# A change to a kernel

A Trainium2 kernel in Tile. Each change is traced through the code before it is run; then its result is given, and at the end why.

## The inputs

From the reference program:

~~~python
D_MODEL = 1024
BATCH = 1
SEQ = 512
DEPTH = 1
MIX_WIDTH = D_MODEL
CONV_WIDTH = MIX_WIDTH // 2
CONV_GROUPS = 8
CONV_K = 3
RET_WIDTH = MIX_WIDTH - CONV_WIDTH
RET_HEADS = 4
RET_HEAD_DIM = RET_WIDTH // RET_HEADS
RET_CHUNK = 128
ROPE_BASE = 10000.0
D_FF = 4 * D_MODEL
NORM_EPS = 1e-6
IN_COLS = 3 * CONV_WIDTH + 4 * RET_WIDTH
HEAD_DIM = 64
N_FOX_HEADS = 8
N_DSA_HEADS = 8
N_IDX_HEADS = 4
IDX_DIM = 64
TOPK_MAX = 256
Q_BLOCK = 128
N_BUCKETS = 32
MAX_DISTANCE = 128
D_FF_2 = 4 * D_MODEL
EPS = 1e-6
FOX_W = N_FOX_HEADS * HEAD_DIM
DSA_W = N_DSA_HEADS * HEAD_DIM
SPLIT_SIZES = [
    FOX_W, FOX_W, FOX_W,
    N_FOX_HEADS,
    DSA_W, DSA_W, DSA_W,
    N_IDX_HEADS * IDX_DIM,
    IDX_DIM,
    N_IDX_HEADS,
    D_MODEL, D_MODEL,
]
D_IN = int(sum(SPLIT_SIZES))
SPLIT_POINTS = [int(v) for v in np.cumsum(SPLIT_SIZES)[:-1]]
_drawn_inputs = setup_inputs
def setup_inputs(seed=0):
    out = dict(first_inputs(seed))
    for name, value in second_inputs(seed + 1).items():
        if name != "x":
            out[name + "_2"] = value
    return out
def setup_inputs(seed=0):
    import zlib
    import numpy as np
    out = dict(_drawn_inputs(seed))
    spreads = {}
    factors = {'ret_norm_g': 2.887,
     'g_norm1_2': 5.156,
     'b_forget_2': 7.234,
     'g_norm2_2': 3.928,
     'g_final_2': 2.906}
    for name, (base, spread) in spreads.items():
        noise = np.random.default_rng([zlib.crc32(name.encode()), seed]).standard_normal(out[name].shape)
        drawn = base * np.exp(spread * noise) if base else spread * noise
        out[name] = __import__('jax').numpy.asarray(drawn.astype(out[name].dtype))
    for name, factor in factors.items():
        out[name] = (out[name] * factor).astype(out[name].dtype)
    return out
~~~

## The kernel

This version passes the check below. Parts that the changes do not touch are left out, as marked.

~~~python
import numpy as np
import concourse.bass as bass
from concourse import mybir
F32 = mybir.dt.float32
F32R = mybir.dt.float32r
AF = mybir.ActivationFunctionType
OP = mybir.AluOpType
AX = mybir.AxisListType
S = 512
D = 1024
NT = S // 128
KT = D // 128
EPS = 1e-6
NEG = -1.0e30
LOWEST = -3.0e38
N_OUT = (1, S, D)
VECS = [("norm1_g", 8), ("conv_w", 12), ("conv_norm_g", 4), ("norm2_g", 8), ("final_norm_g", 8),
        ("g_norm1_2", 8), ("g_norm2_2", 8), ("b_ada_2", 48)]
VOFF, _o = {}, 0
for _n, _c in VECS:
    VOFF[_n] = _o
    _o += _c
NV = _o
def weight_groups():
    g = []
    def full(key, w, c0, n, r0=0):
        for j in range(n):
            g.append(((key, j), w, r0, 8, c0 + 256 * j, 256))
    full("rq", "w_in", 1536, 2)
# ... lines 30 to 36 left out
    for up, down in (((0, 1), 0), ((2,), 1), ((3,), 2), ((), 3)):
        for c in up:
            full("up%d" % c, "w_up", 1024 * c, 4)
        full("dn%d" % down, "w_down", 0, 4, 1024 * down)
    full("qi", "w_in_2", 3080, 1)
    for j in range(2):
# ... lines 43 to 55 left out
    for up, down in (((0, 1), 0), ((2,), 1), ((3,), 2), ((), 3)):
        for c in up:
            full("m%d" % c, "w_mlp1_2", 1024 * c, 4)
        for hf in range(2):
            for kk in range(2):
                g.append((("o%d" % down, 2 * hf + kk), "w_mlp2_2", 1024 * down + 512 * kk, 4, 512 * hf, 512))
    return g
GROUPS = weight_groups()
GIDX = {k[0]: j for j, k in enumerate(GROUPS)}
# ... lines 65 to 111 left out
def dap(ap, off, dims):
    return bass.AP(tensor=ap.tensor, offset=ap.offset + off, ap=dims)
class Kern:
    def __init__(self, nc, tc, I, out, dbg=None):
        self.nc, self.tc, self.I, self.out, self.dbg = nc, tc, I, out, dbg
        self.gdma, self.gsplit = {}, {}
        self.y, self.qkv, self.gates = {}, {}, {}
        self.pend = self.wait = None
    def S8(self, shape, dt=F32, name="s8t"):
        return self.s8.tile(shape, dt, tag="s8", name=name)
    def act(self, nk, dt, name):
        aps = []
        for t0 in range(0, nk, 4):
            t = self.S8([128, min(4, nk - t0), S], dt, name)
            aps += [t[:, j, :] for j in range(min(4, nk - t0))]
        return aps
    def W5(self, name, dt=F32, n=S):
        return self.wk.tile([128, n], dt, tag="w5", name=name)
    def X4(self, name, n=D):
        return self.wk.tile([128, n], F32, tag="x4", bufs=3, name=name)
    def P(self, tag, name):
        return self.ps.tile([128, S], F32, tag=tag, bufs={"M": 3, "A": 2, "B": 2, "C": 1}[tag], name=name)
    def small(self, n, name):
        return self.sm.tile([128, n], F32, tag="sm", name=name)
    def dump(self, name, aps):
        if self.dbg is None or name not in self.dbg:
            return
        for j, ap in enumerate(aps):
            self.nc.gpsimd.dma_start(self.dbg[name][j], ap if ap.dtype == F32 else ap.bitcast(F32))
    def col(self, name, j=0, n=1):
        o = VOFF[name] + j
        return self.V[:, o:o + n]
    def wdma(self, j):
        if j >= len(GROUPS) or j in self.gdma:
            return
        nk, ncol = GROUPS[j][3], GROUPS[j][5]
        if GROUPS[j][0] == ("qi", 0):
            raw = self.S8([128, nk, ncol], F32, "raw")
        else:
            raw = self.wp.tile([128, nk, ncol], F32, tag="raw", bufs=2, name="raw")
        self.nc.sync.dma_start(raw, self.I["wts"][j].rearrange("p (k c) -> p k c", k=nk))
        self.gdma[j] = raw
    def wsplit(self, j, part, parts=2, by_k=False):
        if j >= len(GROUPS):
            return
        nc = self.nc
        self.wdma(j)
        raw = self.gdma[j]
        nk, ncol = GROUPS[j][3], GROUPS[j][5]
        if j not in self.gsplit:
            if GROUPS[j][0] in (("qi", 0), ("m0", 0)):
                hi, lo = (self.S8([128, nk, ncol], F32R, "wqi") for _ in range(2))
            else:
                hi = self.wp.tile([128, nk, ncol], F32R, tag="whi", bufs=2, name="whi")
                lo = self.wp.tile([128, nk, ncol], F32R, tag="wlo", bufs=2, name="wlo")
            self.gsplit[j] = (hi, lo, set())
        hi, lo, done = self.gsplit[j]
        if part in done:
            return
        done.add(part)
        if by_k:
            ks = slice(part * nk // parts, (part + 1) * nk // parts)
            a, b, c = raw[:, ks, :], hi[:, ks, :], lo[:, ks, :]
        else:
            cs = slice(part * ncol // parts, (part + 1) * ncol // parts)
            a, b, c = raw[:, :, cs], hi[:, :, cs], lo[:, :, cs]
        nc.scalar.activation(b, a, AF.Copy)
        nc.vector.tensor_tensor(c, a, b.bitcast(F32), op=OP.subtract)
    def group(self, key):
        j = GIDX[key]
        for p in range(2):
            if j not in self.gsplit or len(self.gsplit[j][2]) < 2:
                self.wsplit(j, p)
        self.wdma(j + 1)
        return self.gsplit[j][0], self.gsplit[j][1]
    def mm3(self, ps, lh, ll, rh, rl, start, stop):
        mm = self.nc.tensor.matmul
        mm(ps, lh, rh, start=start, stop=False)
        mm(ps, lh, rl, start=False, stop=False)
        mm(ps, ll, rh, start=False, stop=stop)
    def tiles_T(self, cols, xh, xl, ts=slice(0, S), ks=None, part=(True, True), pss=None):
        nk = cols[0][0].shape[1]
        ks = list(range(nk)) if ks is None else ks
        n = ts.stop - ts.start
        if pss is None:
            pss = [self.P("M" if j < 3 else "C", "mmps")[:, :n] for j in range(len(cols))]
        for k in ks:
            for ps, (hi, lo, m) in zip(pss, cols):
                cs = slice(m * 128, (m + 1) * 128)
                self.mm3(ps, hi[:, k, cs], lo[:, k, cs], xh[k][:, ts], xl[k][:, ts],
                         part[0] and k == ks[0], part[1] and k == ks[-1])
        return pss
    def tile_N(self, ps, hi, lo, i, xh, xl, k0=0, nk=8, start=True, stop=True):
        mm = self.nc.tensor.matmul
        ts = slice(i * 128, (i + 1) * 128)
        for k in range(nk):
            mm(ps, xh[k0 + k][:, ts], hi[:, k, :], start=start and k == 0, stop=False)
            mm(ps, xl[k0 + k][:, ts], hi[:, k, :], start=False, stop=False)
            mm(ps, xh[k0 + k][:, ts], lo[:, k, :], start=False, stop=stop and k == nk - 1)
    def units_T(self, key, xh, xl, evac, m0=0):
        j = GIDX[key]
        nm = GROUPS[j][5] // 128
        def make(m):
            def mm():
                hi, lo = self.group(key)
                ps, = self.tiles_T([(hi, lo, m)], xh, xl)
                return lambda: evac(m0 + m, ps)
            return mm, [(j + 1, p) for p in range(2) if m == p * (nm // 2)], nm == 4
        return [make(m) for m in range(nm)]
    def units_N(self, key, xh, xl, evac):
        j = GIDX[key]
        def make(b):
            def mm():
                hi, lo = self.group(key)
                ps = self.P("M", "mmps")
                for t in range(2):
                    self.tile_N(ps[:, 256 * t:256 * t + 256], hi, lo, 2 * b + t, xh, xl)
                return lambda: evac(b, ps)
            return mm, [(j + 1, b)], False
        return [make(b) for b in range(2)]
    def later(self, f=None):
        if self.wait:
            self.wait()
        self.wait = f
    def flush(self):
        if self.pend:
            self.pend()
            self.pend = None
    def unit(self, u, front=None, fill=None, chain=None):
        if front:
            front()
        ev = u[0]()
# ... lines 244 to 255 left out
        self.pend = ev
    def rstd(self, dst, ss, n, width, bias=EPS):
        ms = self.small(width, "ms")
        if isinstance(bias, float):
            self.nc.vector.tensor_scalar(ms, ss, 1.0 / n, bias, op0=OP.mult, op1=OP.add)
        else:
            self.nc.vector.scalar_tensor_tensor(ms, ss, 1.0 / n, bias, op0=OP.mult, op1=OP.add)
        self.nc.gpsimd.tensor_tensor(dst, ms, self.mhalf[:, :width], op=OP.pow)
    def colsum(self, ps1, sq, i):
        self.nc.tensor.matmul(ps1, sq[:, i * 128:(i + 1) * 128], self.ones[:, 0:1], start=True, stop=True)
    def hilo(self, hi, lo, src, scale=None):
        nc = self.nc
        if scale is None:
            nc.scalar.activation(hi, src, AF.Copy)
            nc.vector.tensor_tensor(lo, src, hi.bitcast(F32), op=OP.subtract)
        else:
            nc.scalar.mul(hi, src, scale)
            nc.vector.scalar_tensor_tensor(lo, src, scale, hi.bitcast(F32), op0=OP.mult, op1=OP.subtract)
    def bcast_cols(self, cols, tag, name):
        ps = self.P(tag, name)
        for i in range(cols.shape[1]):
            self.nc.tensor.transpose(ps[:, i * 128:(i + 1) * 128], cols[:, i:i + 1].to_broadcast([128, 128]),
                                     self.ident)
        return ps[:, :128 * cols.shape[1]]
    def norm_apply(self, items):
        nc = self.nc
        last = None
        for hi, lo, src, g, rB, shift in items:
            t = self.W5("na")[:, :src.shape[1]]
            nc.vector.scalar_tensor_tensor(t, src, g, rB, op0=OP.mult, op1=OP.mult)
            nc.scalar.activation(hi, t, AF.Identity, bias=shift)
            if last:
                last()
            last = lambda t=t, hi=hi, lo=lo, shift=shift: nc.vector.scalar_tensor_tensor(
                lo, t, shift, hi.bitcast(F32), op0=OP.add, op1=OP.subtract)
        last()
    def start(self):
        nc, I, cp = self.nc, self.I, self.cp
        self.ones = cp.tile([128, 128], F32, name="ones")
        nc.vector.memset(self.ones, 1.0)
        self.mhalf = cp.tile([128, 16], F32, name="mhalf")
        nc.vector.memset(self.mhalf, -0.5)
        warm = self.small(1, "warm")
        nc.scalar.activation(warm, self.ones[:, 0:1], AF.Tanh)
        C = cp.tile([128, NV + 258], F32, name="C")
        nc.gpsimd.dma_start(C, I["consts"])
        self.V, self.ident = C[:, :NV], C[:, NV:NV + 128]
        self.mask, self.ind = C[:, NV + 128:NV + 256], C[:, NV + 256:NV + 258]
        self.ht = [self.S8([128, 4, S], F32, "hT") for _ in range(2)]
        self.h = [self.ht[k // 4][:, k % 4, :] for k in range(KT)]
        raw = self.wp.tile([128, 8, 256], F32, tag="raw", bufs=2, name="raw")
        w0 = I["wts"][0].rearrange("p (k c) -> p k c", k=8)
        for q in range(4):
            ks = slice(2 * q, 2 * q + 2)
            nc.sync.dma_start(self.ht[q // 2][:, 2 * (q % 2):2 * (q % 2) + 2, :], I["x_t"][:, ks, :])
            nc.sync.dma_start(raw[:, ks, :], w0[:, ks, :])
        self.gdma[0] = raw
        self.wdma(1)
        self.rope = self.S8([128, 2, S], F32, "rope")
        nc.gpsimd.dma_start(self.rope, I["k_rope"].rearrange("p (a s) -> p a s", a=2))
        ssq = self.W5("ssq1")
        uh, ul = self.act(KT, F32R, "uh"), self.act(KT, F32R, "ul")
        self.uh, self.ul = uh, ul
        pss = [self.P("M", "mmps") for _ in range(2)]
        for k in range(KT):
            if k % 2 == 0:
                self.wsplit(0, k // 2, 4, by_k=True)
                hi, lo = self.gsplit[0][:2]
            self.hilo(uh[k], ul[k], self.h[k], self.col("norm1_g", k))
            self.tiles_T([(hi, lo, 0), (hi, lo, 1)], uh, ul, ks=[k], part=(k == 0, k == 7), pss=pss)
            if k == 0:
                nc.scalar.activation(ssq, self.h[k], AF.Square)
            else:
                sq = self.W5("sq1")
                nc.scalar.activation(sq, self.h[k], AF.Square)
                nc.vector.tensor_tensor(ssq, sq, ssq, op=OP.add)
        for p in range(2):
            self.wsplit(1, p)
        self.wdma(2)
        self.ssq1 = ssq
        self.rs = cp.tile([128, 4], F32, name="rs1")
        self.rsh = cp.tile([128, 4], F32, name="rsh1")
        return pss
    def stats1(self):
        nc = self.nc
        ps = self.P("B", "st1")
        for i in range(NT):
            self.colsum(ps[:, i:i + 1], self.ssq1, i)
        self.rstd(self.rs, ps[:, 0:4], D, 4)
        nc.vector.tensor_scalar(self.rsh, self.rs, 0.5, None, op0=OP.mult)
    def spread_rstd1(self):
        nc = self.nc
        pb = self.bcast_cols(self.rs, "A", "rB")
        self.rB, self.rBB = self.W5("rB"), self.W5("rBB")
        for a in range(2):
            nc.vector.tensor_tensor(self.rope[:, a, :], pb, self.rope[:, a, :], op=OP.mult)
        nc.scalar.copy(self.rB, pb)
        nc.vector.tensor_tensor(self.rBB, self.rB, self.rB, op=OP.mult)
    def l1_inproj(self, pss0):
        nc = self.nc
        cosT, sinT = self.rope[:, 0, :], self.rope[:, 1, :]
        self.rq, self.rk = self.act(4, F32, "rq"), self.act(4, F32, "rk")
        self.rv = self.S8([128, NT, S], F32, "rv")
        self.G = self.S8([128, NT, S], F32, "G")
        self.yh, self.yl = self.act(8, F32R, "yh"), self.act(8, F32R, "yl")
        self.dec = self.S8([128, 4, S], F32, "dec")
        prod, cv = {}, {}
        rg = {}
        def late_loads():
            nc.gpsimd.dma_start(self.dec, self.I["k_dec"].rearrange("p (h s) -> p h s", h=4))
            rg["b"] = self.W5("rgb")
            nc.gpsimd.dma_start(rg["b"], dap(self.I["ret_norm_g"], 0, [[0, 128], [1, S]]))
        def ev_rope(dst):
            def ev(m, ps):
                t1, t2 = self.W5("rp1"), self.W5("rp2")
                nc.vector.tensor_tensor(t1, ps, cosT, op=OP.mult)
                nc.vector.tensor_tensor(t2[0:64], ps[64:128], sinT[0:64], op=OP.mult)
                nc.vector.tensor_tensor(t2[64:128], ps[0:64], sinT[64:128], op=OP.mult)
                nc.vector.tensor_tensor(dst[m], t1, t2, op=OP.add)
            return ev
        def ev_v(g):
            def ev(b, ps):
                for t in range(2):
                    i = 2 * b + t
                    nc.scalar.mul(self.rv[:, i, g * 256:(g + 1) * 256], ps[:, 256 * t:256 * t + 256],
                                  self.rs[:, i:i + 1])
            return ev
        def ev_g(g):
            def ev(b, ps):
                cs = slice(g * 256, (g + 1) * 256)
                for t in range(2):
                    i = 2 * b + t
                    p = ps[:, 256 * t:256 * t + 256]
                    w = self.W5("th", n=256)
                    nc.scalar.activation(w, p, AF.Tanh, scale=self.rsh[:, i:i + 1])
                    nc.vector.scalar_tensor_tensor(w, w, 1.0, p, op0=OP.add, op1=OP.mult)
                    nc.vector.scalar_tensor_tensor(self.G[:, i, cs], w, self.rsh[:, i:i + 1], rg["b"][:, cs],
                                                   op0=OP.mult, op1=OP.mult)
            return ev
        def ev_cc(j, ps):
            t = self.W5("cp", n=S + 2)
            nc.vector.memset(t[:, 0:2], 0.0)
            nc.vector.tensor_tensor(t[:, 2:], ps, self.rBB, op=OP.mult)
            prod[j] = t
        def ev_ch(j, ps):
            t = prod.pop(j)
            nc.vector.tensor_tensor(t[:, 2:], ps, t[:, 2:], op=OP.mult)
            c = self.W5("cv")
            nc.vector.tensor_scalar(c, t[:, 0:S], self.col("conv_w", j), None, op0=OP.mult)
            nc.vector.scalar_tensor_tensor(c, t[:, 1:S + 1], self.col("conv_w", 4 + j), c, op0=OP.mult, op1=OP.add)
            nc.vector.scalar_tensor_tensor(c, t[:, 2:S + 2], self.col("conv_w", 8 + j), c, op0=OP.mult, op1=OP.add)
            nc.vector.tensor_tensor(c, c, self.rB, op=OP.mult)
            cv[j] = c
        csq = {}
        def ev_cb(j, ps):
            y = cv[j]
            nc.vector.tensor_tensor(y, ps, y, op=OP.mult)
            csq[j] = self.W5("csq")
            nc.scalar.activation(csq[j], y, AF.Square)
# ... lines 415 to 475 left out
        for key, ev in (("rv", ev_v), ("rg", ev_g)):
# ... lines 477 to 482 left out
        def plan(g, *slots):
            for n in slots:
                side.setdefault(n, []).append(lambda: next(g))
# ... lines 486 to 490 left out
        hi, lo = self.group(("rq", 1))
# ... lines 492 to 495 left out
        self.tiles_T([(hi, lo, 0)], self.uh, self.ul, ks=[4, 5, 6, 7], part=(False, True), pss=q2)
# ... lines 497 to 508 left out
    def ada_start(self):
        self.cB = self.X4("cB")
        self.nc.gpsimd.dma_start(self.cB, dap(self.I["c_2"], 0, [[0, 128], [1, D]]))
        self.adac = self.cp.tile([128, 48], F32, name="adacc")
        self.adaj = 0
        self.adaw = {}
    def ada_load(self, j):
        if j < 48:
            self.adaw[j] = self.X4("adaw")
            self.nc.gpsimd.dma_start(self.adaw[j], self.I["w_ada_t"][j])
    def ada_step(self):
# ... lines 520 to 525 left out
        self.nc.vector.scalar_tensor_tensor(w, w, 1.0, self.cB, op0=OP.mult, op1=OP.mult,
                                            accum_out=self.adac[:, j:j + 1])
        self.ada_load(j + 1)
        self.adaj += 1
        if self.adaj == 48:
            self.ada_end()
    def ada_end(self):
        nc = self.nc
        self.ada = self.cp.tile([128, 48], F32, name="ada")
        nc.vector.tensor_tensor(self.ada, self.adac, self.col("b_ada_2", 0, 48), op=OP.add)
        self.cg1 = self.cp.tile([128, 8], F32, name="cg1")
        nc.vector.scalar_tensor_tensor(self.cg1, self.ada[:, 8:16], 1.0, self.col("g_norm1_2", 0, 8),
                                       op0=OP.add, op1=OP.mult)
        nc.vector.tensor_tensor(self.cg1, self.cg1, self.col("final_norm_g", 0, 8), op=OP.mult)
        self.cg2 = self.cp.tile([128, 8], F32, name="cg2")
        nc.vector.scalar_tensor_tensor(self.cg2, self.ada[:, 32:40], 1.0, self.col("g_norm2_2", 0, 8),
                                       op0=OP.add, op1=OP.mult)
        self.gh = self.cp.tile([128, 8], F32, name="gh")
        nc.vector.tensor_scalar(self.gh, self.ada[:, 16:24], 0.5, None, op0=OP.mult)
        self.dump("ada", [self.ada])
    def l1_outproj(self, tails):
        nc = self.nc
        self.u2h, self.u2l = self.act(KT, F32R, "u2h"), self.act(KT, F32R, "u2l")
        self.ssq = self.W5("ssq")
        def ev(m, ps):
            h = self.h[m]
            nc.vector.tensor_tensor(h, ps, h, op=OP.add)
            self.hilo(self.u2h[m], self.u2l[m], h, self.col("norm2_g", m))
            if m == 0:
                nc.scalar.activation(self.ssq, h, AF.Square)
            else:
                sq = self.W5("sq")
                nc.scalar.activation(sq, h, AF.Square)
                nc.vector.tensor_tensor(self.ssq, sq, self.ssq, op=OP.add)
        g0, g1 = self.group(("wo", 0)), None
        j1 = GIDX["wo", 1]
        early = [0, 1, 4, 5, 6, 7]
        c0 = [(g0[0], g0[1], m) for m in range(2)]
        p0 = self.tiles_T(c0, self.yh, self.yl, ks=early[:3], part=(True, False))
        for g in tails:
            next(g)
        self.tiles_T(c0, self.yh, self.yl, ks=early[3:], part=(False, False), pss=p0)
        for p in range(2):
            self.wsplit(j1, p)
        g1 = self.group(("wo", 1))
        c1 = [(g1[0], g1[1], m) for m in range(2)]
        p1 = [self.P("M", "mmps"), self.P("C", "mmps")]
        self.tiles_T(c1, self.yh, self.yl, ks=early[:1], part=(True, False), pss=p1)
        for g in tails:
            next(g)
        self.tiles_T(c1, self.yh, self.yl, ks=early[1:], part=(False, False), pss=p1)
        self.tiles_T(c0, self.yh, self.yl, ks=[2, 3], part=(False, True), pss=p0)
        for p in range(2):
            self.wsplit(j1 + 1, p)
        for m in range(2):
            ev(m, p0[m])
        self.tiles_T(c1, self.yh, self.yl, ks=[2, 3], part=(False, True), pss=p1)
        self.pend = lambda: [ev(2 + m, p1[m]) for m in range(2)]
        for g in (2, 3):
            for u in self.units_T(("wo", g), self.yh, self.yl, ev, 2 * g):
                self.unit(u)
        self.dump("yT", self.yh)
    def l1_rstd2(self):
        nc = self.nc
        self.r2B = self.W5("r2B")
        ps = self.P("A", "r2ps")
        nc.tensor.matmul(ps, self.ones, self.ssq, start=True, stop=True)
        t = self.W5("r2t")
        nc.vector.tensor_scalar(t, ps, 1.0 / D, EPS, op0=OP.mult, op1=OP.add)
        nc.vector.reciprocal(self.r2B, t)
    def up_evac(self, hh, hl, by=None):
        nc = self.nc
        def ev(m, ps, ts=slice(0, S)):
            r = self.W5("relu")[:, :ts.stop - ts.start]
            if by is None:
                nc.scalar.activation(r, ps, AF.Relu)
                nc.vector.tensor_tensor(r, r, r, op=OP.mult)
            else:
                nc.vector.scalar_tensor_tensor(r, ps, 0.0, by, op0=OP.max, op1=OP.mult)
                nc.vector.scalar_tensor_tensor(r, ps, 0.0, r, op0=OP.max, op1=OP.mult)
            nc.scalar.activation(hh[m][:, ts], r, AF.Copy)
            nc.vector.tensor_tensor(hl[m][:, ts], r, hh[m].bitcast(F32)[:, ts], op=OP.subtract)
        return ev
    def mlp_up(self, key, c, uh, ul, store, skip=0, by=None):
        if c not in store:
            store[c] = (self.act(8, F32R, "hdh"), self.act(8, F32R, "hdl"))
        ev = self.up_evac(*store[c], by=by)
        return [u for g in range(skip, 4) for u in self.units_T((key % c, g), uh, ul, ev, 2 * g)]
    def l1_down(self, c, store, acc):
        nc = self.nc
        hh, hl = store[c]
        def ev(m, ps, ts=slice(0, S)):
            h = self.h[m]
            if c == 0:
                nc.scalar.copy(acc[m], ps)
            elif c == 1:
                nc.vector.tensor_tensor(acc[m], ps, acc[m], op=OP.add)
            elif c == 2:
                nc.vector.tensor_tensor(acc[m], ps, acc[m], op=OP.add)
                nc.vector.tensor_tensor(acc[m], acc[m], self.r2B, op=OP.mult)
                nc.vector.tensor_tensor(h, acc[m], h, op=OP.add)
            else:
                nc.vector.tensor_tensor(h, ps, h, op=OP.add)
                self.squares(m, h)
# ... lines 630 to 633 left out
    def squares(self, m, h):
        nc = self.nc
        t = self.X4("sqn").rearrange("p (w c) -> p w c", w=2) if m else None
        d = t if m else self.sqs
        nc.scalar.activation(d[:, 0], h, AF.Square)
        nc.scalar.activation(d[:, 1], h, AF.Square, scale=self.col("final_norm_g", m))
        if m:
            self.later(lambda: nc.vector.tensor_tensor(self.sqs, t, self.sqs, op=OP.add))
# ... lines 642 to 644 left out
        acc = self.act(KT, F32, "acc")
        g = self.group(("up0", 0))
        store[0] = (self.act(8, F32R, "hdh"), self.act(8, F32R, "hdl"))
        pss = self.tiles_T([(g[0], g[1], 0), (g[0], g[1], 1)], self.u2h, self.u2l, ks=[0, 1, 2, 3], part=(True, False))
# ... lines 649 to 651 left out
        self.tiles_T([(g[0], g[1], 0), (g[0], g[1], 1)], self.u2h, self.u2l, ks=[4, 5, 6, 7], part=(False, True),
                     pss=pss)
        ev = self.up_evac(*store[0])
# ... lines 655 to 657 left out
        dn = lambda c: self.l1_down(c, store, acc)
# ... lines 659 to 674 left out
    def boundary(self):
        nc = self.nc
        uh, ul = self.act(KT, F32R, "vh"), self.act(KT, F32R, "vl")
        self.uh, self.ul = uh, ul
        hh, hl = self.hd3
        TS = [slice(0, 256), slice(256, 512)]
        fg = self.col("final_norm_g", 0, 8)
        pss, r1, rf, pb = {}, {}, {}, {}
        def mm(m, th):
            hi, lo = self.gsplit[GIDX["dn3", m // 2]][:2]
            if th == 0:
                pss[m] = self.P("M" if m < 7 else "C", "mmps")
            self.tiles_T([(hi, lo, m % 2)], hh, hl, TS[th], pss=[pss[m][:, TS[th]]])
        def ev(m, th):
            ts = TS[th]
            sq = self.W5("sqh").rearrange("p (w c) -> p w c", w=2)
            h = self.h[m][:, ts]
            nc.vector.tensor_tensor(h, pss[m][:, ts], h, op=OP.add)
            nc.scalar.activation(sq[:, 0], h, AF.Square)
            nc.scalar.activation(sq[:, 1], h, AF.Square, scale=fg[:, m:m + 1])
            self.later(lambda: nc.vector.tensor_tensor(self.sqs[:, :, ts], sq, self.sqs[:, :, ts], op=OP.add))
        def stats(th):
            ps = self.P("A", "bst")
            for w in range(2):
                for i in range(2):
                    self.colsum(ps[:, 2 * w + i:2 * w + i + 1], self.sqs[:, w], 2 * th + i)
            em = self.small(2, "em")
            rf[th] = self.cp.tile([128, 2], F32, name="rf%d" % th)
            r1[th] = self.small(2, "r1")
            nc.vector.tensor_scalar(em, ps[:, 0:2], EPS / D, EPS * EPS, op0=OP.mult, op1=OP.add)
            self.rstd(r1[th], ps[:, 2:4], D, 2, bias=em)
            self.rstd(rf[th], ps[:, 0:2], D, 2)
        def spread(th):
            pb[th] = self.bcast_cols(r1[th], "B", "r1B")
        def apply(th, ks):
            ts = TS[th]
            self.norm_apply([(uh[k][:, ts], ul[k][:, ts], self.h[k][:, ts], self.cg1[:, k:k + 1], pb[th],
                              self.ada[:, k:k + 1]) for k in ks])
        def split(key):
            for p in range(2):
                self.wsplit(GIDX[key], p)
# ... lines 716 to 745 left out
        self.kk, self.sf = self.W5("kk"), self.W5("sf")
        def first_evac(th, pss):
            nc.scalar.copy(self.sf[:, TS[th]], pss[0])
            for m in range(2):
                nc.scalar.copy(self.qi[:, m, TS[th]], pss[1 + m])
        p0 = self.tiles_T(cols, uh, ul, TS[0], ks=[0, 1, 2, 3], part=(True, False))
        stats(1)
        self.tiles_T(cols, uh, ul, TS[0], ks=[4, 5, 6, 7], part=(False, True), pss=p0)
# ... lines 754 to 756 left out
        p1 = self.tiles_T(cols, uh, ul, TS[1], pss=[self.P(t, "mmps")[:, :256] for t in "CAB"])
        split(("qf", 0))
        def rest():
            first_evac(1, p1)
            nc.vector.tensor_copy(self.kk[0:64], self.sf[0:64])
            nc.vector.tensor_copy(self.kk[64:128], self.sf[0:64])
# ... lines 763 to 779 left out
    def l2_small_load(self):
        nc = self.nc
        t = self.S8([128, 2, 8, 128], F32R, "shi")
        self.shi, self.slo = t[:, 0], t[:, 1]
        r = self.X4("sraw").rearrange("p (k c) -> p k c", k=8)
        nc.gpsimd.dma_start(r, self.I["wsmall"])
        nc.scalar.activation(self.shi, r, AF.Copy)
        nc.vector.tensor_tensor(self.slo, r, self.shi.bitcast(F32), op=OP.subtract)
    def l2_forget(self):
        nc, I = self.nc, self.I
        sf = self.sf
        bf = self.bf
        R = slice(96, 104)
# ... lines 793 to 809 left out
        self.wi = self.l2.tile([128, NT, 4], F32, tag="wi", name="wi")
# ... lines 811 to 815 left out
        self.Ft = self.l2.tile([128, NT, 8], F32, tag="Ft", name="Ft")
        nc.vector.tensor_copy(self.Ft, pF.rearrange("p (i c) -> p i c", i=NT)[:, :, 96:104])
        yield
    def bias_load(self):
        nc, I = self.nc, self.I
        self.rb = self.l2.tile([32, 8], F32, tag="rb", name="rb")
        nc.gpsimd.dma_start(self.rb, I["rel_bias_2"])
        self.oh = self.X4("oh", n=640)
        nc.gpsimd.dma_start(self.oh[0:32], I["k_onehot"])
        self.bf = self.l2.tile([128, 1], F32, tag="bf", name="bf")
        nc.gpsimd.dma_start(self.bf[96:104], dap(I["b_forget_2"], 0, [[1, 8], [1, 1]]))
    def bias_table(self):
        nc = self.nc
        t = self.X4("rbt", n=640)
        for c0, n in ((0, 512), (512, 128)):
            p = self.P("A", "rbp")
            nc.tensor.matmul(p[0:8, :n], self.rb, self.oh[0:32, c0:c0 + n], start=True, stop=True)
            nc.vector.tensor_copy(t[0:8, c0:c0 + n], p[0:8, :n])
        nc.gpsimd.dma_start(self.bd, t[0:8])
    def l2_select(self):
        nc = self.nc
        self.sel = self.S8([128, 3, S], F32, "sel")
        for i in (3, 2, 1):
            W = 128 * (i + 1)
            isc = self.W5("isc")
            for hd in range(4):
                R = slice(64 * (hd % 2), 64 * (hd % 2) + 64)
# ... lines 843 to 856 left out
            for r in range(16):
                m8 = self.sm.tile([128, 8], F32, tag="m8", bufs=2, name="m8")
# ... lines 859 to 872 left out
        def evq(m, ps):
            nc.scalar.mul(q[m], ps, 0.125)
        def evk(m, ps):
            nc.scalar.copy(k[m], ps)
        def evv(g):
            return lambda b, ps: nc.scalar.copy(v[:, 2 * b:2 * b + 2, g * 256:(g + 1) * 256],
                                                ps.rearrange("p (t c) -> p t c", t=2))
# ... lines 880 to 886 left out
    def gate_units(self, kind):
        g = self.gates[kind] = self.act(KT, F32, "g" + kind)
        ev = lambda m, ps: self.nc.scalar.activation(g[m], ps, AF.Tanh, scale=0.5)
        return [u for j in range(4) for u in self.units_T(("g" + kind, j), self.uh, self.ul, ev, 2 * j)]
    def yacts(self, kind):
        self.y[kind] = (self.act(4, F32R, "y%sh" % kind), self.act(4, F32R, "y%sl" % kind))
# ... lines 893 to 898 left out
        def ev_bf(m, ps):
            g = self.gates["f"][m]
            nc.vector.scalar_tensor_tensor(g, g, 1.0, ps, op0=OP.add, op1=OP.mult)
# ... lines 902 to 916 left out
            def front(n=n, tick=tick):
                if n in (1, 4):
                    step(fg, 1)
                if tick:
                    at.front()
# ... lines 922 to 944 left out
        def ev(m, ps):
            t = self.W5("br")
            nc.vector.scalar_tensor_tensor(t, self.gates["d"][m], 1.0, ps, op0=OP.add, op1=OP.mult)
            nc.vector.tensor_tensor(t, t, self.gates["f"][m], op=OP.add)
            self.hilo(self.mh[m], self.ml[m], t)
# ... lines 950 to 955 left out
    def l2_wout(self):
        nc = self.nc
        self.sqc = self.W5("sqc")
        TS = [slice(0, 256), slice(256, 512)]
        pss, r, pb = {}, {}, {}
        def ev(m, ps):
            x = self.x2[m]
            nc.vector.scalar_tensor_tensor(x, ps, self.gh[:, m:m + 1], x, op0=OP.mult, op1=OP.add)
            if m == 0:
                nc.scalar.activation(self.sqc, x, AF.Square)
            else:
                s = self.W5("sq2")
                nc.scalar.activation(s, x, AF.Square)
                self.later(lambda: nc.vector.tensor_tensor(self.sqc, s, self.sqc, op=OP.add))
        def evh(m, th):
            ts = TS[th]
            x = self.x2[m][:, ts]
            q = self.W5("sqh")[:, :256]
            nc.vector.scalar_tensor_tensor(x, pss[m][:, ts], self.gh[:, m:m + 1], x, op0=OP.mult, op1=OP.add)
            nc.scalar.activation(q, x, AF.Square)
            self.later(lambda: nc.vector.tensor_tensor(self.sqc[:, ts], q, self.sqc[:, ts], op=OP.add))
        def mm(m, th):
            hi, lo = self.gsplit[GIDX["wo2", m // 2]][:2]
            if th == 0:
                pss[m] = self.P("M" if m < 7 else "C", "mmps")
            self.tiles_T([(hi, lo, m % 2)], self.mh, self.ml, TS[th], pss=[pss[m][:, TS[th]]])
        def stats(th):
            ps = self.P("A", "nst")
            for i in range(2):
                self.colsum(ps[:, i:i + 1], self.sqc, 2 * th + i)
            r[th] = self.small(2, "r22")
            self.rstd(r[th], ps[:, 0:2], D, 2)
        def spread(th):
            pb[th] = self.bcast_cols(r[th], "B", "r2Bp")
        def apply(th, ks):
            ts = TS[th]
            self.norm_apply([(uh[k][:, ts], ul[k][:, ts], self.x2[k][:, ts], self.cg2[:, k:k + 1], pb[th],
                              self.ada[:, 24 + k:25 + k]) for k in ks])
        def split(key):
            for p in range(2):
                self.wsplit(GIDX[key], p)
# ... lines 997 to 1001 left out
        self.tiles_T(cols, self.mh, self.ml, ks=[4, 5, 6, 7], part=(False, True), pss=p0)
# ... lines 1003 to 1005 left out
        uh, ul = self.act(KT, F32R, "wh"), self.act(KT, F32R, "wl")
        self.uh, self.ul = uh, ul
# ... lines 1008 to 1041 left out
        split(("m0", 1))
        q1 = self.gsplit[GIDX["m0", 1]]
        c1 = [(q1[0], q1[1], m) for m in range(2)]
        self.tiles_T(c0, uh, ul, TS[0], ks=[5, 6, 7], part=(False, True), pss=pa)
        spread(1)
        apply(1, range(KT))
        pc = self.tiles_T(c1, uh, ul, TS[0], pss=[self.P(t, "mmps")[:, :256] for t in "MC"])
        for m in range(2):
            upv(m, pa[m], TS[0])
        pb_ = self.tiles_T(c0, uh, ul, TS[1])
        self.wdma(GIDX["m0", 2])
        for m in range(2):
            upv(2 + m, pc[m], TS[0])
        split(("m0", 2))
        for m in range(2):
            upv(m, pb_[m], TS[1])
        pd = self.tiles_T(c1, uh, ul, TS[1], pss=[self.P(t, "mmps")[:, :256] for t in "MC"])
        self.pend = lambda: [upv(2 + m, pd[m], TS[1]) for m in range(2)]
        self.dump("x2", self.x2)
        return store
    def x2_natural(self):
        nc = self.nc
        self.x2n = [self.S8([128, 2, D], F32, "x2n") for _ in range(2)]
        for i in range(NT):
            for hf in range(2):
                ps = self.P("AB"[hf], "x2T")
                for j in range(4):
                    nc.tensor.transpose(ps[:, j * 128:(j + 1) * 128], self.x2[4 * hf + j][:, i * 128:(i + 1) * 128],
                                        self.ident)
                nc.scalar.copy(self.x2n[i // 2][:, i % 2, hf * 512:(hf + 1) * 512], ps)
            yield
        self.gB = self.S8([128, 2, D], F32, "gB")
        nc.gpsimd.dma_start(self.gB[:, 1, :], dap(self.I["g_final_2"], 0, [[0, 128], [1, D]]))
        for hf in range(2):
            nc.scalar.copy(self.gB[:, 0, hf * 512:(hf + 1) * 512],
                           self.bcast_cols(self.ada[:, 40 + 4 * hf:44 + 4 * hf], "AB"[hf], "g2p"))
        yield
    def l2_down(self, c, store):
        nc = self.nc
        hh, hl = store[c]
        last = c == 3
        if last:
            self.ssf = self.small(8, "ssf")
        units = []
        for hf in range(2):
            cs = slice(hf * 512, (hf + 1) * 512)
            pss = {}
            def make(kk, i, hf=hf, cs=cs, pss=pss):
                key = ("o%d" % c, 2 * hf + kk)
                def ev():
                    if kk == 0:
                        return
                    t = self.W5("dt")
                    x = self.x2n[i // 2][:, i % 2, cs]
                    nc.vector.tensor_tensor(t, pss[i], self.gB[:, 0, cs], op=OP.mult)
                    nc.vector.tensor_tensor(x, t, x, op=OP.add)
                    if last:
                        nc.scalar.activation(t, x, AF.Square, accum_out=self.ssf[:, 2 * i + hf:2 * i + hf + 1])
                        if hf == 0:
                            nc.vector.tensor_tensor(x, x, self.gB[:, 1, cs], op=OP.mult)
                        else:
                            self.finish(i)
                def mm():
                    hi, lo = self.group(key)
                    if kk == 0:
                        pss[i] = self.P("A" if i < 2 else "B", "dn")
                    self.tile_N(pss[i], hi, lo, i, hh, hl, 4 * kk, 4, start=(kk == 0), stop=(kk == 1))
                    return ev
                return mm, [(GIDX[key] + 1, i // 2)] if i % 2 == 0 else [], True
            units += [make(kk, i) for kk in range(2) for i in range(NT)]
        return units
    def finish(self, i):
        nc = self.nc
        r, s1 = self.small(1, "fr"), self.small(1, "fs")
        nc.vector.tensor_tensor(s1, self.ssf[:, 2 * i:2 * i + 1], self.ssf[:, 2 * i + 1:2 * i + 2], op=OP.add)
        self.rstd(r, s1, D, 1)
        of = self.out.rearrange("b s d -> (b s) d")
        x0, x1 = (self.x2n[i // 2][:, i % 2, hf * 512:(hf + 1) * 512] for hf in range(2))
        nc.vector.scalar_tensor_tensor(x1, x1, r, self.gB[:, 1, 512:], op0=OP.mult, op1=OP.mult)
        nc.sync.dma_start(of[i * 128:(i + 1) * 128, 512:], x1)
        nc.scalar.mul(x0, x0, r)
        nc.sync.dma_start(of[i * 128:(i + 1) * 128, :512], x0)
    def l2_mlp(self, store):
        up = lambda c, **k: self.mlp_up("m%d", c, self.uh, self.ul, store, **k)
        dn = lambda c: self.l2_down(c, store)
        xn = self.x2_natural()
        for n, f in enumerate((lambda: up(0, skip=2), lambda: up(1), lambda: dn(0), lambda: up(2), lambda: dn(1),
                               lambda: up(3), lambda: dn(2), lambda: dn(3))):
            for j, u in enumerate(f()):
                if n == 0 and j < 4:
                    next(xn)
                if n == 1 and j == 0:
                    next(xn)
                self.unit(u)
        self.flush()
    def build(self, upto=99):
        tc = self.tc
        from contextlib import ExitStack
        with ExitStack() as st:
            P = lambda name, bufs, **kw: st.enter_context(tc.tile_pool(name=name, bufs=bufs, **kw))
# ... lines 1142 to 1144 left out
            self.wk = P("work", 7)
            self.sm = P("small", 8)
            self.l2 = P("l2", 1)
            dr = P("dram", 1, space=bass.MemoryType.DRAM)
            self.x1d = [dr.tile([128, S], F32, name="x1d%d" % k) for k in range(KT)]
            self.fd = dr.tile([8, S], F32, name="fd")
            self.bd = dr.tile([8, 640], F32, name="bd")
# ... lines 1152 to 1168 left out
class Attention:
    def __init__(self, K):
        self.K, self.nc = K, K.nc
        self.ticks = [(kind, h, ii) for kind in "fd" for h in range(8) for ii in ((3, 0), (2, 1))]
        self.n = 0
        self.lg, self.bh, self.PT, self.qk = {}, {}, {}, {}
        self.pv_at, self.yev = {}, None
    def done(self):
        return self.n > len(self.ticks) + 1
    def bias(self, t):
        if t >= len(self.ticks) or t % 2:
            return
        kind, h, _ = self.ticks[t]
        bh = self.K.W5("bh")
        if kind == "f":
            self.nc.sync.dma_start(bh, dap(self.K.fd, h * S, [[0, 128], [1, S]]))
        else:
            self.nc.sync.dma_start(bh, dap(self.K.bd, h * 640, [[1, 128], [1, S]]))
        self.bh[t // 2] = bh
    def prep(self, t):
# ... lines 1189 to 1196 left out
        for i in ii:
            W = 128 * (i + 1)
# ... lines 1199 to 1206 left out
    def front(self):
# ... lines 1208 to 1210 left out
        if n < len(self.ticks):
            kind, h, ii = self.ticks[n]
            q, k, _ = K.qkv[kind]
            R = slice(64 * (h % 2), 64 * (h % 2) + 64)
            self.qk[n] = []
            for i in ii:
                W = 128 * (i + 1)
# ... lines 1218 to 1249 left out
    def chain_a(self):
        nc, K, n = self.nc, self.K, self.n
        self.bias(n + 2)
        parts = []
        if n < len(self.ticks):
            lg = self.lg[n]
            o = 0
            for i, ps in zip(self.ticks[n][2], self.qk.pop(n)):
                W = 128 * (i + 1)
                st = K.sm.tile([128, 4], F32, tag="st", bufs=6, name="st")
                parts.append((lg[:, o:o + W], ps[:, :W], st))
                o += W
        for d, ps, st in parts:
# ... lines 1263 to 1265 left out
        for d, ps, st in parts:
            nc.scalar.activation(d, d, AF.Exp, bias=st[:, 1:2], accum_out=st[:, 2:3])
        self.parts = parts
    def chain_b(self):
        nc, K, n, parts = self.nc, self.K, self.n, self.parts
        for j, (dst, src) in enumerate(self.tev):
            (nc.scalar.copy if j == 0 else nc.vector.tensor_copy)(dst, src)
        if self.yev:
            self.yev()
            self.yev = None
        for d, ps, st in parts:
            nc.vector.reciprocal(st[:, 3:4], st[:, 2:3])
            nc.vector.tensor_scalar(d, d, st[:, 3:4], None, op0=OP.mult)
        self.prep(n + 1)
        self.n += 1
_INS = ["x", "norm1_g", "w_in", "conv_w", "conv_norm_g", "ret_norm_g", "w_out", "norm2_g", "w_up", "w_down",
        "final_norm_g", "c_2", "w_ada_2", "b_ada_2", "g_norm1_2", "w_in_2", "b_forget_2", "rel_bias_2",
        "w_branch_fox_2", "w_branch_dsa_2", "w_out_2", "g_norm2_2", "w_mlp1_2", "w_mlp2_2", "g_final_2"]
def kernel(**inputs):
# ... lines 1285 to 1289 left out
    I = {n: nc.dram_tensor(n, a.shape, mybir.dt.from_np(a.dtype), kind="ExternalInput").ap()
         for n, a in arrays.items()}
    out = nc.dram_tensor("out_0", N_OUT, F32, kind="ExternalOutput").ap()
# ... lines 1293 to 1297 left out
~~~

## The check

Each version is built for the chip and then run in the instruction-level simulator with its race detector on. The run must end, and the outputs must be finite and agree with the reference within bounds. A version can fail by a data race, a semaphore race, a deadlock, NaN or inf, wrong values, a read of memory that it has not written, or a refusal by the build. The simulator fills memory that was never written with NaN and refuses most reads of bytes that still belong to an earlier tile. Tile gives a tile its slot at its first write; tiles of one tag take their slots in the order in which the code first writes them, while other ready work may be reordered; a deadlock over slots is found when the kernel is built.

## Change 1, to the kernel above

~~~diff
--- before.py
+++ after.py
@@ -14,6 +14,7 @@
 NEG = -1.0e30
 LOWEST = -3.0e38
 N_OUT = (1, S, D)
+LAG = 3
 VECS = [("norm1_g", 8), ("conv_w", 12), ("conv_norm_g", 4), ("norm2_g", 8), ("final_norm_g", 8),
         ("g_norm1_2", 8), ("g_norm2_2", 8), ("b_ada_2", 48)]
 VOFF, _o = {}, 0
@@ -305,10 +306,9 @@
         self.h = [self.ht[k // 4][:, k % 4, :] for k in range(KT)]
         raw = self.wp.tile([128, 8, 256], F32, tag="raw", bufs=2, name="raw")
         w0 = I["wts"][0].rearrange("p (k c) -> p k c", k=8)
-        for q in range(4):
-            ks = slice(2 * q, 2 * q + 2)
-            nc.sync.dma_start(self.ht[q // 2][:, 2 * (q % 2):2 * (q % 2) + 2, :], I["x_t"][:, ks, :])
-            nc.sync.dma_start(raw[:, ks, :], w0[:, ks, :])
+        for a, b in ((0, 1), (1, 2), (2, 4), (4, 6), (6, 8)):
+            nc.sync.dma_start(raw[:, a:b, :], w0[:, a:b, :])
+            nc.sync.dma_start(self.ht[a // 4][:, a % 4:a % 4 + b - a, :], I["x_t"][:, a:b, :])
         self.gdma[0] = raw
         self.wdma(1)
         self.rope = self.S8([128, 2, S], F32, "rope")
@@ -317,18 +317,26 @@
         uh, ul = self.act(KT, F32R, "uh"), self.act(KT, F32R, "ul")
         self.uh, self.ul = uh, ul
         pss = [self.P("M", "mmps") for _ in range(2)]
-        for k in range(KT):
-            if k % 2 == 0:
-                self.wsplit(0, k // 2, 4, by_k=True)
-                hi, lo = self.gsplit[0][:2]
-            self.hilo(uh[k], ul[k], self.h[k], self.col("norm1_g", k))
-            self.tiles_T([(hi, lo, 0), (hi, lo, 1)], uh, ul, ks=[k], part=(k == 0, k == 7), pss=pss)
+        def square(k):
             if k == 0:
                 nc.scalar.activation(ssq, self.h[k], AF.Square)
             else:
                 sq = self.W5("sq1")
                 nc.scalar.activation(sq, self.h[k], AF.Square)
-                nc.vector.tensor_tensor(ssq, sq, ssq, op=OP.add)
+                self.later(lambda: nc.vector.tensor_tensor(ssq, sq, ssq, op=OP.add))
+        for k in range(KT):
+            if k < 2:
+                self.wsplit(0, k, 8, by_k=True)
+            elif k % 2 == 0:
+                self.wsplit(0, k // 2, 4, by_k=True)
+            hi, lo = self.gsplit[0][:2]
+            self.hilo(uh[k], ul[k], self.h[k], self.col("norm1_g", k))
+            self.tiles_T([(hi, lo, 0), (hi, lo, 1)], uh, ul, ks=[k], part=(k == 0, k == 7), pss=pss)
+            if k >= LAG:
+                square(k - LAG)
+        for k in range(KT - LAG, KT):
+            square(k)
+        self.later()
         for p in range(2):
             self.wsplit(1, p)
         self.wdma(2)
@@ -562,24 +570,24 @@
         early = [0, 1, 4, 5, 6, 7]
         c0 = [(g0[0], g0[1], m) for m in range(2)]
         p0 = self.tiles_T(c0, self.yh, self.yl, ks=early[:3], part=(True, False))
+        for p in range(2):
+            self.wsplit(j1, p)
         for g in tails:
             next(g)
         self.tiles_T(c0, self.yh, self.yl, ks=early[3:], part=(False, False), pss=p0)
-        for p in range(2):
-            self.wsplit(j1, p)
         g1 = self.group(("wo", 1))
         c1 = [(g1[0], g1[1], m) for m in range(2)]
         p1 = [self.P("M", "mmps"), self.P("C", "mmps")]
-        self.tiles_T(c1, self.yh, self.yl, ks=early[:1], part=(True, False), pss=p1)
+        self.tiles_T(c1, self.yh, self.yl, ks=early[:2], part=(True, False), pss=p1)
         for g in tails:
             next(g)
-        self.tiles_T(c1, self.yh, self.yl, ks=early[1:], part=(False, False), pss=p1)
+        self.tiles_T(c1, self.yh, self.yl, ks=early[2:4], part=(False, False), pss=p1)
         self.tiles_T(c0, self.yh, self.yl, ks=[2, 3], part=(False, True), pss=p0)
         for p in range(2):
             self.wsplit(j1 + 1, p)
         for m in range(2):
             ev(m, p0[m])
-        self.tiles_T(c1, self.yh, self.yl, ks=[2, 3], part=(False, True), pss=p1)
+        self.tiles_T(c1, self.yh, self.yl, ks=early[4:] + [2, 3], part=(False, True), pss=p1)
         self.pend = lambda: [ev(2 + m, p1[m]) for m in range(2)]
         for g in (2, 3):
             for u in self.units_T(("wo", g), self.yh, self.yl, ev, 2 * g):
@@ -1081,46 +1089,80 @@
         hh, hl = store[c]
         last = c == 3
         if last:
-            self.ssf = self.small(8, "ssf")
+            self.ssf, self.base = self.l2.tile([128, 12], F32, name="ssf"), self.l2.tile([128, 4], F32, name="base")
         units = []
         for hf in range(2):
             cs = slice(hf * 512, (hf + 1) * 512)
             pss = {}
             def make(kk, i, hf=hf, cs=cs, pss=pss):
                 key = ("o%d" % c, 2 * hf + kk)
-                def ev():
-                    if kk == 0:
-                        return
-                    t = self.W5("dt")
+                halves = last and hf == 1 and i == NT - 1
+                def residual(ps, cs, acc):
+                    n = cs.stop - cs.start
+                    t = self.W5("dt")[:, :n]
                     x = self.x2n[i // 2][:, i % 2, cs]
-                    nc.vector.tensor_tensor(t, pss[i], self.gB[:, 0, cs], op=OP.mult)
+                    nc.vector.tensor_tensor(t, ps, self.gB[:, 0, cs], op=OP.mult)
                     nc.vector.tensor_tensor(x, t, x, op=OP.add)
                     if last:
-                        nc.scalar.activation(t, x, AF.Square, accum_out=self.ssf[:, 2 * i + hf:2 * i + hf + 1])
-                        if hf == 0:
-                            nc.vector.tensor_tensor(x, x, self.gB[:, 1, cs], op=OP.mult)
-                        else:
-                            self.finish(i)
+                        nc.scalar.activation(t, x, AF.Square, accum_out=self.ssf[:, acc:acc + 1])
+                def ev():
+                    if kk == 0 or halves:
+                        return
+                    residual(pss[i], cs, 3 * i + hf)
+                    if last:
+                        self.scaled(i, hf)
                 def mm():
                     hi, lo = self.group(key)
                     if kk == 0:
-                        pss[i] = self.P("A" if i < 2 else "B", "dn")
-                    self.tile_N(pss[i], hi, lo, i, hh, hl, 4 * kk, 4, start=(kk == 0), stop=(kk == 1))
+                        pss[i] = [self.P(t, "dn")[:, :256] for t in "MC"] if halves else self.P("AB"[i // 2], "dn")
+                    if not halves:
+                        self.tile_N(pss[i], hi, lo, i, hh, hl, 4 * kk, 4, start=(kk == 0), stop=(kk == 1))
+                        return ev
+                    for b in range(2):
+                        bs = slice(256 * b, 256 * b + 256)
+                        self.tile_N(pss[i][b], hi[:, :, bs], lo[:, :, bs], i, hh, hl, 4 * kk, 4, start=(kk == 0),
+                                    stop=(kk == 1))
+                        if kk == 1:
+                            if b == 0:
+                                self.flush()
+                            residual(pss[i][b], slice(cs.start + 256 * b, cs.start + 256 * b + 256), 3 * i + 1 + b)
+                            self.scaled(i, 1 + b)
                     return ev
                 return mm, [(GIDX[key] + 1, i // 2)] if i % 2 == 0 else [], True
             units += [make(kk, i) for kk in range(2) for i in range(NT)]
         return units
-    def finish(self, i):
-        nc = self.nc
-        r, s1 = self.small(1, "fr"), self.small(1, "fs")
-        nc.vector.tensor_tensor(s1, self.ssf[:, 2 * i:2 * i + 1], self.ssf[:, 2 * i + 1:2 * i + 2], op=OP.add)
-        self.rstd(r, s1, D, 1)
+    def scaled(self, i, part):
+        nc = self.nc
+        x = self.x2n[i // 2][:, i % 2, :]
+        g = self.gB[:, 1, :]
+        ss = self.ssf[:, 3 * i:3 * i + 3]
+        base = self.base[:, i:i + 1]
+        final = i == NT - 1
+        if part == 0:
+            nc.vector.tensor_scalar(base, ss[:, 0:1], 1.0 / D, EPS, op0=OP.mult, op1=OP.add)
+            nc.vector.tensor_tensor(x[:, :512], x[:, :512], g[:, :512], op=OP.mult)
+            return
+        if final and part == 1:
+            nc.vector.scalar_tensor_tensor(base, ss[:, 1:2], 1.0 / D, base, op0=OP.mult, op1=OP.add)
+            nc.vector.tensor_tensor(x[:, 512:768], x[:, 512:768], g[:, 512:768], op=OP.mult)
+            return
+        ms, r = self.small(1, "ms"), self.small(1, "fr")
+        nc.vector.scalar_tensor_tensor(ms, ss[:, part:part + 1], 1.0 / D, base, op0=OP.mult, op1=OP.add)
+        nc.gpsimd.tensor_tensor(r, ms, self.mhalf[:, 0:1], op=OP.pow)
         of = self.out.rearrange("b s d -> (b s) d")
-        x0, x1 = (self.x2n[i // 2][:, i % 2, hf * 512:(hf + 1) * 512] for hf in range(2))
-        nc.vector.scalar_tensor_tensor(x1, x1, r, self.gB[:, 1, 512:], op0=OP.mult, op1=OP.mult)
-        nc.sync.dma_start(of[i * 128:(i + 1) * 128, 512:], x1)
-        nc.scalar.mul(x0, x0, r)
-        nc.sync.dma_start(of[i * 128:(i + 1) * 128, :512], x0)
+        if final:
+            nc.vector.tensor_tensor(x[:, 768:], x[:, 768:], g[:, 768:], op=OP.mult)
+            self.later()
+            nc.vector.tensor_scalar(x[:, 512:], x[:, 512:], r, None, op0=OP.mult)
+            nc.sync.dma_start(of[i * 128:(i + 1) * 128, 512:], x[:, 512:])
+            nc.scalar.mul(x[:, :512], x[:, :512], r)
+            nc.scalar.dma_start(of[i * 128:(i + 1) * 128, :512], x[:, :512])
+            return
+        def end():
+            nc.scalar.mul(x[:, :512], x[:, :512], r)
+            nc.vector.scalar_tensor_tensor(x[:, 512:], x[:, 512:], r, g[:, 512:], op0=OP.mult, op1=OP.mult)
+            nc.sync.dma_start(of[i * 128:(i + 1) * 128, :], x)
+        self.later(end)
     def l2_mlp(self, store):
         up = lambda c, **k: self.mlp_up("m%d", c, self.uh, self.ul, store, **k)
         dn = lambda c: self.l2_down(c, store)
~~~

### Trace

1. The hunks in order.
   - Adds `LAG = 3`.
   - `start` loads: four pairs of DMAs become five, of sizes 1, 1, 2, 2, 2 in k, `raw` before `ht`. Touches `raw` (tag "raw") and `ht` (tag "s8").
   - `start` loop: squares move into `square(k)`, run LAG behind, with the adds deferred through `self.later`. The split of group 0 is called with `parts=8` for k < 2 and `parts=4` after. Touches tags "w5", "whi", "wlo" and two "M" banks.
   - `l1_outproj`: the split of `j1` moves before the first `next(g)`, and the ks of `c1` are redistributed.
   - `l2_down`: `ssf` becomes [128,12] and `base` [128,4] in pool `l2`. The last row tile of the second half is done as two 256-column pieces in tags "M" and "C".
   - `finish` is replaced by `scaled`, with a deferred `end` and one DMA on the scalar queue.

2. Loads in `start`. The pairs (a, b) are (0,1), (1,2), (2,4), (4,6), (6,8). For (0,1): `ht[0][:, 0:1]` receives `x_t[:, 0:1]`. For (2,4): `ht[0][:, 2:4]`. For (4,6): a // 4 = 1 and a % 4 = 0, so `ht[1][:, 0:2]`. For (6,8): `ht[1][:, 2:4]`. Are all eight k of both tensors covered? Yes, each once, and no pair crosses the boundary at 4. Shapes agree on both sides, and Tile orders the readers after each DMA's completion.

3. Split of group 0, by hand. `wsplit(j, part, parts, by_k)` keeps one set per group: `self.gsplit[j] = (hi, lo, set())`. It records `part` alone: `if part in done: return`, then `done.add(part)`. The number `parts` is not part of the record. Does mixing 8 and 4 keep every slice covered?
   - k = 0: `wsplit(0, 0, 8, by_k=True)`. `done` is empty, so it becomes {0}. With nk = 8, `ks = slice(0, 1)`. `hi[:, 0]` and `lo[:, 0]` are written.
   - k = 1: `wsplit(0, 1, 8, by_k=True)`. `done` becomes {0, 1}, `ks = slice(1, 2)`. Plane 1 is written.
   - k = 2: the `elif k % 2 == 0` branch calls `wsplit(0, 1, 4, by_k=True)`. Part 1 is already in `done`, from the eighths, so the call returns. The slice it stood for, 1 * 8 // 4 = 2 to 4, is not written.
   - k = 4: `wsplit(0, 2, 4)`; part 2 is new, and planes 4 and 5 are written.
   - k = 6: `wsplit(0, 3, 4)`; part 3 is new, and planes 6 and 7 are written.

   At the end `done` is {0, 1, 2, 3}, the same as before the change, but planes 2 and 3 of `hi` and `lo` have no writer.

4. Who reads those planes? At k = 2, `self.tiles_T([(hi, lo, 0), (hi, lo, 1)], uh, ul, ks=[k], ...)` reaches `mm3(ps, hi[:, k, cs], lo[:, k, cs], ...)` with k = 2, and the next trip uses k = 3. Could another call fill them first? `wsplit(1, p)` works on group 1 and comes after the loop. `group` calls `wsplit` only while `len(self.gsplit[j][2]) < 2`, and the length is 4. No other printed line writes these tiles: `hi` and `lo` are allocated inside `wsplit` and written only by its `nc.scalar.activation(b, a, AF.Copy)` and the subtract.
   In the printed code group 0 is also the first user of tags "whi" and "wlo", so nothing of an earlier weight is there either. The stationary operand of six matmuls per column tile at k = 2 and 3 is therefore memory that was never written, which the simulator holds as NaN. The two PSUM tiles `pss`, the first half of the `rq` projection, are what these matmuls write. This holds on every schedule.

5. Deferred squares. At k = 3, `square(0)` writes `ssq`; at k = 4, `square(1)` makes `sq` and queues the add. Each call of `square` has its own `sq`, so the lambda binds the right tile. After the loop, k = 5, 6, 7 are squared, and `self.later()` runs the last add. `ssq` is still the first "w5" tile written, and about two `sq` tiles are live at a time against 7 slots. All seven adds are issued before `stats1` reads `ssq1`; no fault here.

6. `l1_outproj`. `early = [0, 1, 4, 5, 6, 7]`. For `c1`: `early[:2]` gives 0, 1; `early[2:4]` gives 4, 5; `early[4:] + [2, 3]` gives 6, 7, 2, 3. All eight appear once, with start on k = 0 and stop on k = 3. `wsplit(j1, p)` runs earlier, while `g0` is still in use, and "whi" has two slots, so group j1 takes the other slot. `wsplit(j1 + 1, p)` needs `g0`'s slot, and the last reads of `c0` are written just before it, as before the change. The generators behind `tails` are left out.

7. `l2_down` for c = 3. For hf = 0, `ev` uses column 3 * i and `scaled(i, 0)` sets `base[:, i]`. For hf = 1 and i = 0 to 2, column 3 * i + 1 is read back as `ss[:, 1:2]`. For i = 3 the pieces use columns 10 and 11, read as `ss[:, 1:2]` and `ss[:, 2:3]` of `ssf[:, 9:12]`. No column is read before its `accum_out`. Sum of squares / D + EPS comes out complete in each case.
   The two pieces take "M" and "C", separate banks, each a group that starts at kk = 0 and stops at kk = 1. The PSUM page's warning about two open groups in one bank does not apply, because the banks differ.
   `self.flush()` inside the last `mm` runs the evacuation of i = 2, which queues its `end`; `self.later()` in the final branch then issues that `end`. The body of `unit` is partly left out; the returned `ev` does nothing for `halves`.

8. `scaled` operands. GpSimd's `pow` reads `ms` and `mhalf`, both in SBUF, which respects the rule that it cannot touch PSUM. The scalar queue's DMA is a plain fp32 copy, which the DMA page of the Trainium skill allows on ACT. `x[:, :512]` carries the gain from part 0 and `x[:, 512:]` gets it in `end` or in the final branch, so each half is scaled once.

9. Weighing. The output tail and the `l1_outproj` reordering close. The fault in step 3 is met first and is certain: part 1 of eight and part 1 of four share one entry in `done`, so planes 2 and 3 of the first weight group are read without ever having been written. The first thing wrong is the read itself. The forecast is a failure by a read of unwritten memory in the matmul at k = 2 of `start`.

Verdict before the run: it reads memory that it has not written, or goes out of bounds (chance of passing: 3 in 100).

### Result

The version read memory that it had not written, or went out of bounds.

~~~text
RuntimeError: Attempt to read data for sbuf tensor whi_122 (id: 20) accessed memory that's uninitialized
~~~

## Trying a fix

Steps 3 and 4 found this fault. `whi_122` is the `hi` tile of group 0, read at planes 2 and 3 after part 1 of four was skipped as done. A repair must number all parts on one scale; doing so in `start` leaves other users of `done` alone.

~~~diff
--- before.py
+++ after.py
@@ -326,8 +326,5 @@
                 self.later(lambda: nc.vector.tensor_tensor(ssq, sq, ssq, op=OP.add))
         for k in range(KT):
-            if k < 2:
-                self.wsplit(0, k, 8, by_k=True)
-            elif k % 2 == 0:
-                self.wsplit(0, k // 2, 4, by_k=True)
+            self.wsplit(0, k, 8, by_k=True)
             hi, lo = self.gsplit[0][:2]
             self.hilo(uh[k], ul[k], self.h[k], self.col("norm1_g", k))
~~~

Parts 0 to 7 of eight are distinct, and part k writes plane k of `hi` and `lo` just before the matmuls of that k read it. The set then holds eight entries, which still satisfies the test for fewer than two in `group`. No tile is added. The remaining risk is a second fault in the output tail, with its deferred `end` and its half pieces, or in the generators of `tails`; the printed lines show none. Chance of passing: 88 in 100.

The patched version passed the check.

The pass confirms that the planes left unwritten were the fault, and the patch cures it; the patched version was not run on a chip. It gives up the two-plane splits from k = 2 on: six calls replace three. "must number all parts on one scale" is too strong: storing `parts` beside `part` in `done` would also do. The patch leaves `wsplit` as it was, so a later caller that mixes subdivisions of one group could meet the same fault. "still satisfies the test for fewer than two" is wrong: eight entries fail `< 2`, so `group` splits nothing.

## Why change 1 failed

A slice whose write is skipped has no writer, so a record of finished work has to identify the slice; a bare part number does so only while every call for that buffer uses the same subdivision. The rule comes from the code: `done` holds `part` alone, while the planes come from `part` and `parts` together. Before the change, group 0 was split into quarters throughout. By that code a chip would be harmed too (not run): it would multiply by whatever bytes lie in those planes, giving a wrong `rq` projection.

The trace in hindsight. The forecast was right. Step 3 decided it by listing the calls from k = 0 to 6, and step 4 correctly carried it to the matmul operand.

Step 8 has one inexact claim: "`x[:, 512:]` gets it in `end` or in the final branch". For the last row tile, columns 512 to 767 get the gain earlier, under `if final and part == 1`; only `x[:, 768:]` gets it in the later `if final` branch. Its conclusion, one scaling each, stands.

Step 7's statement that the flush "runs the evacuation of i = 2" leans on `unit`, partly left out. The pass of the patched version settles the doubts on `l1_outproj` and the tail for the check.

To carry over. When a change calls a helper that skips work already done with two different subdivisions of one buffer, check that the skip record tells the subdivisions apart, by listing the slices written on each call.
